# Order and guards of the first weight, K and V loads on the SP queue at the end of the paired projection products

A Trainium2 kernel in raw Bass, reviewed for correctness before it was run.

## The reference

~~~python
import math
import jax, jax.numpy as jnp
from jax import lax
import numpy as np
D_MODEL = 1024
BATCH = 1
SEQ = 2048
DEPTH = 1
CHUNK = 64
Q_BLOCK = 128
ATT_HEADS = 4
ATT_HEAD_DIM = 64
ATT_V_DIM = 2 * ATT_HEAD_DIM
ATT_QK_WIDTH = 2 * ATT_HEADS * ATT_HEAD_DIM
ATT_WIDTH = ATT_HEADS * ATT_V_DIM
CONV_WIDTH = D_MODEL // 2
CONV_K = 3
ROPE_THETA = 500000.0
ROPE_DIM = ATT_HEAD_DIM // 4
NORM_EPS = 1e-6
SUBLN_EPS = 1e-5
N_BRANCH = 2
SPLIT_SIZES = (ATT_QK_WIDTH, ATT_QK_WIDTH, ATT_WIDTH, ATT_WIDTH,
               CONV_WIDTH, CONV_WIDTH, CONV_WIDTH, CONV_WIDTH,
               D_MODEL, D_MODEL)
IN_WIDTH = sum(SPLIT_SIZES)
kernel_name = "hybrid_diffattn_shortconv_gated_block"
def rmsnorm(x, w, eps):
    xf = x.astype(jnp.float32)
    xf = xf * lax.rsqrt(jnp.mean(xf * xf, axis=-1, keepdims=True) + eps)
    return (xf * w.astype(jnp.float32)).astype(x.dtype)
def partial_rotary(t, positions):
    half = ROPE_DIM // 2
    freqs = ROPE_THETA ** (-jnp.arange(0, ROPE_DIM, 2, dtype=jnp.float32) / ROPE_DIM)
    ang = positions.astype(jnp.float32)[..., None] * freqs
    cos = jnp.cos(ang)[:, :, None, :].astype(t.dtype)
    sin = jnp.sin(ang)[:, :, None, :].astype(t.dtype)
    t1, t2, rest = t[..., :half], t[..., half:ROPE_DIM], t[..., ROPE_DIM:]
    return jnp.concatenate([t1 * cos - t2 * sin, t2 * cos + t1 * sin, rest], axis=-1)
def diff_attention(q, k, v, positions, lam):
    b, s = q.shape[0], q.shape[1]
    nb = s // Q_BLOCK
    scale = 1.0 / math.sqrt(ATT_HEAD_DIM)
    k_chunk = positions // CHUNK
    q_blocks = jnp.moveaxis(q.reshape(b, nb, Q_BLOCK, 2 * ATT_HEADS, ATT_HEAD_DIM), 1, 0)
    p_blocks = jnp.moveaxis(positions.reshape(b, nb, Q_BLOCK), 1, 0)
    def one_block(args):
        qb, pb = args
        sc = jnp.einsum('bqhd,bkhd->bhqk', qb, k,
                        preferred_element_type=jnp.float32) * scale
        mask = k_chunk[:, None, None, :] <= (pb // CHUNK)[:, None, :, None]
        sc = jnp.where(mask, sc, jnp.finfo(jnp.float32).min)
        pr = jax.nn.softmax(sc, axis=-1).reshape(b, ATT_HEADS, 2, Q_BLOCK, s)
        a = pr[:, :, 0] - lam * pr[:, :, 1]
        return jnp.einsum('bhqk,bkhe->bqhe', a.astype(v.dtype), v)
    out = lax.map(one_block, (q_blocks, p_blocks))
    return jnp.moveaxis(out, 0, 1).reshape(b, s, ATT_HEADS, ATT_V_DIM)
def short_conv(u, w):
    return lax.conv_general_dilated(u, w.astype(u.dtype), window_strides=(1,),
                                    padding=[(CONV_K - 1, 0)],
                                    dimension_numbers=('NWC', 'WIO', 'NWC'),
                                    feature_group_count=CONV_WIDTH)
def setup_inputs(seed: int = 0) -> dict:
    key = jax.random.key(seed)
    ks = jax.random.split(key, 16)
    f32 = jnp.float32
    x = jax.random.normal(ks[0], (BATCH, SEQ, D_MODEL), f32)
    positions = jnp.broadcast_to(jnp.arange(SEQ, dtype=jnp.int32)[None, :], (BATCH, SEQ))
    pre_norm_w = 1.0 + 0.02 * jax.random.normal(ks[1], (DEPTH, D_MODEL), f32)
    w_in = jax.random.normal(ks[2], (DEPTH, D_MODEL, IN_WIDTH), f32) * D_MODEL ** -0.5
    merge_bias = 0.01 * jax.random.normal(ks[3], (DEPTH, N_BRANCH, D_MODEL), f32)
    lambda_q1 = 0.1 * jax.random.normal(ks[4], (DEPTH, ATT_HEAD_DIM), f32)
    lambda_k1 = 0.1 * jax.random.normal(ks[5], (DEPTH, ATT_HEAD_DIM), f32)
    lambda_q2 = 0.1 * jax.random.normal(ks[6], (DEPTH, ATT_HEAD_DIM), f32)
    lambda_k2 = 0.1 * jax.random.normal(ks[7], (DEPTH, ATT_HEAD_DIM), f32)
    subln_w = 1.0 + 0.02 * jax.random.normal(ks[8], (DEPTH, ATT_V_DIM), f32)
    w_att_out = jax.random.normal(ks[9], (DEPTH, ATT_WIDTH, D_MODEL), f32) * ATT_WIDTH ** -0.5
    conv_w = jax.random.normal(ks[10], (DEPTH, CONV_K, 1, CONV_WIDTH), f32) * CONV_K ** -0.5
    w_conv_out = jax.random.normal(ks[11], (DEPTH, CONV_WIDTH, D_MODEL), f32) * CONV_WIDTH ** -0.5
    w_out = jax.random.normal(ks[12], (DEPTH, D_MODEL, D_MODEL), f32) * D_MODEL ** -0.5
    post_norm_w = 1.0 + 0.02 * jax.random.normal(ks[13], (DEPTH, D_MODEL), f32)
    return {"x": x, "positions": positions, "pre_norm_w": pre_norm_w, "w_in": w_in,
            "merge_bias": merge_bias, "lambda_q1": lambda_q1, "lambda_k1": lambda_k1,
            "lambda_q2": lambda_q2, "lambda_k2": lambda_k2, "subln_w": subln_w,
            "w_att_out": w_att_out, "conv_w": conv_w, "w_conv_out": w_conv_out,
            "w_out": w_out, "post_norm_w": post_norm_w}
def reference(x, positions, pre_norm_w, w_in, merge_bias, lambda_q1, lambda_k1,
              lambda_q2, lambda_k2, subln_w, w_att_out, conv_w, w_conv_out,
              w_out, post_norm_w):
    b, s, _ = x.shape
    split_idx = list(np.cumsum(SPLIT_SIZES)[:-1])
    for layer in range(DEPTH):
        lambda_init = 0.8 - 0.6 * math.exp(-0.3 * layer)
        h = rmsnorm(x, pre_norm_w[layer], NORM_EPS)
        proj = h @ w_in[layer]
        (q, k, v, z_att, gb, gc, u, z_conv, g_att, g_conv) = jnp.split(proj, split_idx, axis=-1)
        q = partial_rotary(q.reshape(b, s, 2 * ATT_HEADS, ATT_HEAD_DIM), positions)
        k = partial_rotary(k.reshape(b, s, 2 * ATT_HEADS, ATT_HEAD_DIM), positions)
        v = v.reshape(b, s, ATT_HEADS, ATT_V_DIM)
        lam = (jnp.exp(jnp.sum(lambda_q1[layer].astype(jnp.float32) * lambda_k1[layer].astype(jnp.float32)))
               - jnp.exp(jnp.sum(lambda_q2[layer].astype(jnp.float32) * lambda_k2[layer].astype(jnp.float32)))
               + lambda_init)
        att = diff_attention(q, k, v, positions, lam)
        att = rmsnorm(att, subln_w[layer], SUBLN_EPS) * (1.0 - lambda_init)
        att = att.reshape(b, s, ATT_WIDTH) * jax.nn.silu(z_att)
        y_att = att @ w_att_out[layer]
        cv = gb * short_conv(gc * u, conv_w[layer])
        y_conv = (cv * jax.nn.silu(z_conv)) @ w_conv_out[layer]
        m = (jax.nn.sigmoid(g_att + merge_bias[layer, 0]) * y_att
             + jax.nn.sigmoid(g_conv + merge_bias[layer, 1]) * y_conv)
        x = x + rmsnorm(m @ w_out[layer], post_norm_w[layer], NORM_EPS)
    return x
_drawn_inputs = setup_inputs
def setup_inputs(seed=0):
    import zlib
    import numpy as np
    out = dict(_drawn_inputs(seed))
    spreads = {}
    factors = {'merge_bias': 8.0,
     'lambda_k1': 3.875,
     'lambda_q2': 4.14,
     'subln_w': 5.938,
     'post_norm_w': 3.885}
    for name, (base, spread) in spreads.items():
        noise = np.random.default_rng([zlib.crc32(name.encode()), seed]).standard_normal(out[name].shape)
        drawn = base * np.exp(spread * noise) if base else spread * noise
        out[name] = __import__('jax').numpy.asarray(drawn.astype(out[name].dtype))
    for name, factor in factors.items():
        out[name] = (out[name] * factor).astype(out[name].dtype)
    return out
~~~

## The kernel before

This version failed with a data race:

~~~text
RaceCondition: Single-core race (core 0)
WRITE(w0) without proper synchronization with prior op READ(a_op2) which is PE instruction #3322, but this WRITE is only synchronized with PE instructions through #3320. The current op is SDMA packets on HWDGE queue of SP (qSPDynamicHW) engines 0,1,2,3,4,5,6,7,8,9,10,11,12,13,14,15 (#354 on engine 0).
Prior Instruction I-7167 :  PE Matmult out=[dt.float32@bank2_set:[[512, 128], [1, 512]]] in=[dt.float32r@ht2_set+4608:[[8192, 128], [1, 512]], dt.float32r@a_op2_set:[[1024, 128], [1, 128]]] start_tensor_calc=False stop_tensor_calc=False tile_size=(128, 128) tile_position=(0, 0) 
Current Instruction I-695 :  SP DMACopy wait:S[proj_done]>=178 out=[dt.float32@w0_set:[[2048, 128], [1024, 2], [1, 512]]] in=[dt.float32@split_s_set+2621440:[[1024, 256], [1, 1], [1, 512]]] queue=qSPDynamicHW mode=Copy oob_is_err=True cce_op=AluOpType.bypass single_packet=False ant_dge_precooked=False  update:S[unit_w0]+=16
~~~

Parts that the change does not touch are left out, as marked.

~~~python
from contextlib import ExitStack
import numpy as np
import concourse.bass as bass
import concourse.mybir as mybir
from concourse.alu_op_type import AluOpType as ALU
ACT = mybir.ActivationFunctionType
F32 = mybir.dt.float32
F32R = mybir.dt.float32r
I32 = mybir.dt.int32
AX_X = mybir.AxisListType.X
P = 128
D = 1024
S = 2048
KT = D // P
CHUNK_SHIFT = 6
VH = 4
SH = 2 * VH
HD = 64
VD = 128
WIDTH = 512
ROPE = HD // 4
HALF = ROPE // 2
REST = HD - ROPE
THETA = 500000.0
EPS = 1e-6
SUB_EPS = 1e-5
LAMBDA_INIT = 0.8 - 0.6
SCALE = HD ** -0.5
MASKED = -1e30
LOWEST = -3e38
BLK = 512
NB = S // BLK
NT = S // P
QPB = BLK // P
QK_TILES = 8
Z_TILES = 4
CONV_TILES = 16
GATE_TILES = 16
N_TILES = QK_TILES + Z_TILES + CONV_TILES + GATE_TILES
# ... lines 40 to 42 left out
LINE = QK_TILES + Z_TILES + CONV_TILES
CONV_P = Z_TILES
QK_P = CONV_P + CONV_TILES
PIECES = GATE_TILES + KT
QK_ORDER = (0, 1, 4, 5, 2, 3, 6, 7)
GATE_PAIRS = 4
LINE_PAIRS = LINE // 2 + GATE_PAIRS
PAIR_ORDER = (0, 1, 2, 3, 12, 10, 4, 5, 13, 11, 6, 7, 14, 8, 9, 15, 16, 17)
ONE_PAIR = ("P1", "P5", "P6", "P7", "P2", "P4", "P3")
FIRST_TWO = ("P1", "P2", "P5", "P6", "P7", "P4", "P3")
LAST_TWO = ("P1", "P5", "P6", "P7", "P4", "P2", "P3")
X, Y = LINE_PAIRS - 2, LINE_PAIRS - 1
PRODUCTS = ([(q, x) for x in FIRST_TWO for q in (0, 1)] + [(q, x) for q in range(2, X) for x in ONE_PAIR]
            + [(q, x) for x in LAST_TWO for q in (X, Y)])
POS = {qx: i for i, qx in enumerate(PRODUCTS)}
S_SUMS = ("S1", "S2", "S3", "S4")
S_POS = {qx: i for i, qx in enumerate(
    [(q, x) for x in S_SUMS for q in (0, 1)] + [(q, x) for q in range(2, X) for x in S_SUMS]
    + [(q, x) for x in S_SUMS for q in (X, Y)])}
SUM_POS = {qx: i for i, qx in enumerate(
# ... lines 63 to 65 left out
A_SLOTS = 6
def tile(q, x):
    return 2 * PAIR_ORDER[q] + x
def product_at(i):
    return 2 * LINE + i + 1
def split_at(i):
# ... lines 72 to 74 left out
SEQ = ([(p, b) for p in range(LINE) for b in (0, 1)]
# ... lines 76 to 78 left out
AT = {pb: i for i, pb in enumerate(SEQ)}
H_ORDER = (2, 0, 1, 3)
FIRST_PAIR_P = QK_P + 4
SLOTS = 14
TURN = (6.28125, 0.00193500518798828125, 3.01991693e-07)
ROUND = 1.5 * 2 ** 23
PI_BELOW = 3.1415925
TILES = VH * NT
PAIRS = TILES // 2
QB = 2 * P
UNIT = [(bb, g) for bb in range(NB) for g in range(0 if H_ORDER[bb] < 2 else 2 * GATE_PAIRS, GATE_TILES)]
UNITS = len(UNIT)
FIRST_G = [min(g for b, g in UNIT if b == bb) for bb in range(NB)]
PER_UNIT = 3 * KT
LEAD = 2 * PER_UNIT
K_IN, V_IN, Q_IN = 2 * 16, 16, 4 * 16
RING = 5
WO_ORDER = (4, 5, 7, 0, 1, 2, 3, 6)
WO_AT = ((0, 1), (2, 3), (4,), (5,), (6,), (7,), (), ())
WO_KEPT = 3
USES = 2 * KT + 2 * QPB
# ... lines 100 to 147 left out
class Plan:
# ... lines 149 to 171 left out
    def keys(self, G):
        return P * (self.tile(G)[1] + 1) if self.causal else S
# ... lines 174 to 224 left out
def build(nc, t):
    with ExitStack() as whole:
        def sem(name):
            return whole.enter_context(nc.semaphore(name))
        def held(name, shape, dt=F32, ctx=whole):
            return ctx.enter_context(nc.sbuf_tensor(name, shape, dt))
        def scratch(name, shape):
            return nc.dram_tensor(name, shape, F32, kind="Internal").ap()
        bank = [whole.enter_context(nc.psum_tensor(f"bank{i}", [P, 512], F32)) for i in range(8)]
# ... lines 234 to 414 left out
        piece_stored = [sem(f"piece_stored{i}") for i in range(2)]
        proj_done, dve_done = sem("proj_done"), sem("dve_done")
        hi_done, sig_done = sem("hi_done"), sem("sig_done")
        rot_cos, rot_sin, rot_sum = sem("rot_cos"), sem("rot_sin"), sem("rot_sum")
# ... lines 419 to 457 left out
        def by_plan(eng, attend):
            eng.wait_ge(flag_ready, 1)
            causal = eng.value_load(causal_flag[0:1, 0:1], min_val=0, max_val=1)
            with eng.If(causal == 1):
                attend(Plan(True))
            with eng.Else():
                attend(Plan(False))
        def by_heads(i):
            return stage[i % 4][:].rearrange("p s n -> p (s n)").rearrange("p (h s e) -> p h s e", h=VH, s=2)
# ... lines 467 to 476 left out
        def formed(eng, p, b):
            q, side = PAIR_ORDER.index(p // 2), p % 2
            if b < 2:
                eng.wait_ge(proj_done, AT[p, b] + 1)
            elif (side, b) == (0, 2):
                eng.wait_ge(proj_done, product_at(POS[q, "P2"]))
            elif (side, b) == (1, 3):
                eng.wait_ge(sum_done, SUM_POS[q, "C22"] + 1)
# ... lines 485 to 491 left out
        def a_source(i):
            q, x = PRODUCTS[i]
            if x in ("P1", "P2", "P4"):
                return half_of(raw_pair[q % 2][x == "P4"], 0 if x == "P1" else 1)
            return (s_3 if x == "P7" else s_124)[q % 2][:].rearrange("p (k c) -> p k c", c=P)
# ... lines 497 to 502 left out
        T_SUMS, T_ORDER = (3, 1, 2, 4), (1, 2, 3, 4)
# ... lines 504 to 512 left out
        def _(sp):
# ... lines 514 to 557 left out
                    sp.wait_ge(table_stored, 48)
                else:
                    sp.wait_ge(piece_lo_done, q - 1)
                if q < GATE_TILES:
                    sp.dma_start(piece_raw[q % 2][:], t["w_in"][(G0 + q) * P:(G0 + q + 1) * P, :]
                                 ).then_inc(piece_loaded[q % 2], 32)
                else:
                    ms = slice((q - GATE_TILES) * P, (q - GATE_TILES + 1) * P)
                    for half, name in enumerate(("w_att_out", "w_conv_out")):
                        sp.dma_start(piece_raw[q % 2][:, half * 512:half * 512 + 512].rearrange("p (k c) -> p k c", c=P),
                                     t[name][:, ms].rearrange("(k p) c -> p k c", p=P)).then_inc(piece_loaded[q % 2], 16)
            def store_piece(q):
                sp.wait_ge(piece_lo_done, q + 1)
                sp.dma_start(split_s[q], piece[q % 2][:].bitcast(F32)).then_inc(piece_stored[q % 2], 16)
            def load_half_pair(q, x):
                if q == 0:
                    sp.wait_ge(w_lo_done, LINE - 2 + x + 5)
                    sp.wait_ge(w_hi_done, LINE - 2 + x + 5)
                elif q == 1:
                    sp.wait_ge(ht_stored, 16 * 2 * (NB - 1))
                    sp.wait_ge(t_sum, 8)
                else:
                    sp.wait_ge(s_sum, S_POS[q - 2, "S4"] + 1)
                    sp.wait_ge(w_lo_done, split_at(max(POS[q - 2, y] for y in ("P1", "P2", "P4"))))
                n = tile_of(tile(q, x))
                sp.dma_start(raw_pair[q % 2][x][:], t["w_in"][n * P:(n + 1) * P, :]).then_inc(raw_loaded[q % 2], 16)
            def load_tables(half):
                cs = slice(half * S // 2, (half + 1) * S // 2)
                sp.dma_start(cos_t[:], rope_s[0, :, cs]).then_inc(table_in, 16)
                sp.dma_start(sin_t[:], rope_s[1, :, cs]).then_inc(table_in, 16)
            def before_tile(p):
                if 4 <= p + 2 < LINE:
                    load_tile(p + 2)
                if 1 <= p <= 2 * (NB - 1):
                    i, h = divmod(p - 1, 2)
                    sp.dma_start(ht_s[i][:, 4 * h:4 * h + 4], ht[H_ORDER[i + 1]][:, 4 * h:4 * h + 4].bitcast(F32)
                                 ).then_inc(ht_stored, 16)
                if p == LINE - 2:
                    for q in (0, 1):
                        for x in range(2):
                            load_half_pair(q, x)
                if p == CONV_P:
                    sp.wait_ge(table_sin, 2)
                    sp.dma_start(rope_s[0], cos_z[:]).then_inc(table_stored, 16)
                    sp.dma_start(rope_s[1], sin_z[:]).then_inc(table_stored, 16)
                    sp.wait_ge(chunk_step, 4)
                    sp.dma_start(chunk_s, kc_z[0:1, :]).then_inc(table_stored, 16)
                if p == CONV_P + 1:
                    load_piece(0)
                    load_piece(1)
                if p == QK_P - 1:
                    load_tables(0)
            def store_block(p, b):
                kind, j = kind_of(p), place_of(p)
                st = stage_at(p, b)
                cs = slice(b * BLK, (b + 1) * BLK)
                if kind == "conv" and j != 3:
                    return
                sp.wait_ge(dve_done, done_at(p, b))
                if kind == "z":
                    sp.dma_start(z_s[p * P:(p + 1) * P, cs], stage[st][:, 0, :]).then_inc(stored[st], 16)
                elif kind == "gate":
                    sp.dma_start(gate_s[(p - LINE) * P:(p - LINE + 1) * P, cs], stage[st][:, 0, :]
                                 ).then_inc(stored[st], 16)
                elif kind == "conv":
                    c0 = (p - CONV_P) // 4 * P
                    sp.dma_start(cv_s[:, c0:c0 + P, cs].rearrange("s p e -> p s e"), stage[st][:]
                                 ).then_inc(stored[st], 16)
                elif j:
                    for lo, hi, row in segments(j):
                        sp.dma_start(qk_s[tile_of(p) // 4, :, row:row + hi - lo, cs].rearrange("s p e -> p s e"),
                                     stage[st][lo:hi]).then_inc(stored[st], 16)
                else:
                    for half in range(2):
                        rows = qk_s[tile_of(p) // 4, half, :, cs].rearrange("(h r) n -> h r n", r=HD)
                        for a in range(2):
                            sp.dma_start(rows[:, a * HALF:(a + 1) * HALF, :], stage[st][a * HD:(a + 1) * HD, half, :]
                                         ).then_inc(stored[st], 16)
            for p in range(LINE):
                qa, qb = pieces_at(p)
                before_tile(p)
                if qa is not None:
                    store_piece(qa)
                    if qa + 2 < PIECES:
                        load_piece(qa + 2)
                for b in range(2):
                    store_block(p, b)
                if qb is not None:
                    store_piece(qb)
                    if qb + 2 < PIECES:
                        load_piece(qb + 2)
            def load_k(plan, pair, c):
                i = plan.slot(pair * NT, c)
                for half in range(2):
                    sp.dma_start(k_sl[i][half * HD:(half + 1) * HD].bitcast(F32),
                                 qk_s[1, half, pair * P:(pair + 1) * P, c:c + BLK].rearrange("(h j) n -> j h n", h=2)
                                 ).then_inc(k_loaded[i], 16)
            def load_v(plan, pair, c):
                i = plan.slot(pair * NT, c)
                sp.dma_start(v_sl[i][:].bitcast(F32), v_s[pair, :, c // P:c // P + QPB]).then_inc(v_loaded[i], 16)
            def load_q(plan, B):
                pair, ti = plan.tile(2 * B)
                qs = slice(ti // 2 * QB, ti // 2 * QB + QB)
                for half in range(2):
                    for at in (0, HD):
                        sp.dma_start(q_st[B % 2][at:at + HD, half].bitcast(F32),
                                     qk_s[0, half, pair * P:(pair + 1) * P, qs].rearrange("(h j) n -> j h n", h=2)
                                     ).then_inc(q_loaded[B % 2], 16)
            def load_unit(u, half=None):
                if u >= 4:
                    if half:
                        sp.wait_ge(unit_done, u - 1)
                    else:
                        sp.wait_ge(unit_half, u - 1)
                for x in range(2) if half is None else (half,):
                    sp.dma_start(unit_weights(u)[:, :, 4 * x:4 * x + 4].bitcast(F32),
                                 split_s[UNIT[u][1]].rearrange("p s (k c) -> p s k c", k=KT)[:, :, 4 * x:4 * x + 4]
                                 ).then_inc(first_in[u] if u < 2 else unit_w[2 * (u % 2) + x], 16)
            for q in (0, 1):
                store_block(tile(q, 0), 2)
            for q in (2, 3):
                for x in range(2):
                    load_half_pair(q, x)
            for b, x in ((3, 1), (2, 1)):
                for q in (0, 1):
                    store_block(tile(q, x), b)
            for x in range(2):
                load_half_pair(4, x)
            for q in (0, 1):
                store_block(tile(q, 0), 3)
            for q in range(2, X):
                if q == 2:
                    sp.wait_ge(ht_lo_done, 2 * NT + 16)
                    load_tables(1)
                for x in range(2):
                    store_block(tile(q, x), 2)
                if q + 3 < LINE_PAIRS:
                    for x in range(2):
                        load_half_pair(q + 3, x)
                for x in range(2):
                    store_block(tile(q, x), 3)
            sp.wait_ge(proj_done, product_at(POS[Y, "P5"]))
            for i, s_ in enumerate(stored):
                sp.wait_ge(s_, 16 * stored_to(FIRST_PAIR_P, i))
            sp.wait_ge(table_stored, 48)
            sp.dma_start(kc[:], chunk_s.to_broadcast([P, S])).then_inc(kc_in, 16)
            load_q(Plan(True), 0)
            load_q(Plan(True), 1)
            sp.wait_ge(proj_done, product_at(POS[Y, "P6"]))
            load_k(Plan(True), 0, 0)
            sp.wait_ge(proj_done, product_at(POS[Y, "P7"]))
            load_unit(0)
            load_unit(1)
            for c in range(BLK, S, BLK):
                load_k(Plan(True), 0, c)
            sp.wait_ge(proj_done, product_at(POS[X, "P2"] - 1))
            load_unit(2)
            load_v(Plan(True), 0, 0)
            sp.wait_ge(proj_done, product_at(POS[X, "P3"] - 1))
            load_unit(3)
            for c in range(BLK, S, BLK):
                load_v(Plan(True), 0, c)
            def store_gate(u):
                bb, g = UNIT[u]
                sp.wait_ge(gate_out, u + 1)
                c0 = H_ORDER[bb] * BLK
                sp.dma_start(gate_s[g * P:(g + 1) * P, c0:c0 + BLK], gate_st[u % 2][:]
                             ).then_inc(gate_stored[u % 2], 16)
            def load_h(bb, k):
                sp.dma_start(h_slot(bb, k).bitcast(F32), ht_s[bb - 1][:, k]).then_inc(ht_in[k // 2], 16)
            def store_att(plan, B):
                pair, ti = plan.tile(2 * B)
                sp.wait_ge(o_lo_done, B + 1)
                sp.dma_start(att_s[:, pair * VD:(pair + 1) * VD, ti // 2 * QB:ti // 2 * QB + QB]
                             .rearrange("s p e -> p s e"), o_st[B % 2][:]).then_inc(att_stored[B % 2], 16)
            def load_branch(n, k):
                b = NB - 1 - n
                src = (att_s, cv_s)[k // 4]
                sp.dma_start(br[k][:].bitcast(F32),
                             src[:, k % 4 * P:(k % 4 + 1) * P, b * BLK:(b + 1) * BLK].rearrange("s p n -> p s n")
                             ).then_inc(br_in[k // 4], 16)
            def load_wa(m):
                sp.dma_start(wa[m][:].bitcast(F32), split_s[GATE_TILES + m].rearrange("p s (k c) -> p s k c", k=KT)
                             ).then_inc(wa_in[wa_group(m)], 16)
            def load_wo(i):
                k = WO_ORDER[i]
                sp.dma_start(wo_raw[k][:], t["w_out"][k * P:(k + 1) * P, :]
                             ).then_inc(wo_kept if i < WO_KEPT else wo_in[i - WO_KEPT], 16)
            def ring_load(n, i):
                b = NB - 1 - n
                place = ring_at(n, i)
                g = n * USES + i - RING
                if g >= 0:
                    was_n, was = divmod(g, USES)
                    if was >= 2 * KT:
                        sp.wait_ge(y_stored[place], 16 * rows_before(n, i))
                    elif was % 2:
                        sp.wait_ge(m_sum, was_n * KT + was // 2 + 1)
                    else:
                        sp.wait_ge(m_lo_done, was_n * KT + was // 2 + 1)
                if i < 2 * KT:
                    r0 = (i % 2) * D + (i // 2) * P
                    src = gate_s[r0:r0 + P, b * BLK:(b + 1) * BLK]
                else:
                    r0 = b * BLK + (i - 2 * KT) // 2 * P
                    src = t["x"][r0:r0 + P, (i % 2) * 512:(i % 2) * 512 + 512]
                sp.dma_start(ring[place][:], src).then_inc(ring_loaded[place], 16)
            def gates(part):
                for x in range(part[0], part[1]):
                    u, i = divmod(x, PER_UNIT)
                    bb, g = UNIT[u]
                    at = g - FIRST_G[bb]
                    if g == GATE_TILES - 1 and i == 5 and bb < NB - 1:
                        sp.wait_ge(ht_free, bb + 1)
                        for k in (6, 7):
                            load_h(bb + 1, k)
                    if i == PER_UNIT // 2 - 1 and 4 <= u + 2 < UNITS:
                        load_unit(u + 2, 0)
                    if i == PER_UNIT - 1:
                        if 4 <= u + 2 < UNITS:
                            load_unit(u + 2, 1)
                        if u >= 1:
                            store_gate(u - 1)
                        if u == 1:
                            for x, s_ in enumerate(stored):
                                sp.wait_ge(s_, 16 * stored_in_all(x))
                        if 1 <= at <= 6 and bb < NB - 1:
                            load_h(bb + 1, at - 1)
                        if bb == NB - 1 and at in (1, 3, 5):
                            load_wa(at // 2)
            def attend(plan):
                gates((0, LEAD))
                for R in plan.rounds:
                    G = R + 1
                    pair = G // NT
                    if G % 2 == 0 and 2 <= G < TILES - 2:
                        sp.wait_ge(qk_done, 2 * plan.before(G))
                        load_q(plan, G // 2 + 1)
                    if R >= 5 and R % 2 == 1 and R <= TILES + 3:
                        store_att(plan, (R - 5) // 2)
                    if R % 2 == 0 and 2 <= R <= TILES:
                        B = R // 2 - 1
                        if B >= 2:
                            sp.wait_ge(o_gated, B - 1)
                        pr, ti = plan.tile(2 * B)
                        sp.dma_start(z_in[B % 2][:], z_s[pr * VD:(pr + 1) * VD, ti // 2 * QB:ti // 2 * QB + QB]
                                     ).then_inc(z_loaded[B % 2], 16)
                    if R % 2 == 1 and 3 <= R <= TILES + 1:
                        B = (R - 3) // 2
                        gone = [c // BLK for c in range(0, S, BLK)
                                if plan.last_use(2 * B, c) or plan.last_use(2 * B + 1, c)]
                        if gone:
                            sp.wait_ge(pv_done, B + 1)
                        if gone and 2 * B >= TILES - NT:
                            for s_ in att_stored:
                                sp.wait_ge(s_, 16 * NT // 2)
                        for c in gone:
                            if 2 * B < TILES - NT:
                                load_v(plan, 2 * B // NT + 1, plan.next_keys(2 * B, c * BLK))
                            elif c:
                                load_branch(0, (None, 1, 0, 7)[c])
                            if c == 1 and 2 * B >= TILES - NT:
                                for s_ in att_stored:
                                    sp.wait_ge(s_, 16 * (PAIRS - NT // 2 + 2) // 2)
                                load_branch(0, 2)
                                load_branch(0, 3)
                                if not plan.causal:
                                    load_wa(3)
                    if plan.causal:
                        if TILES - 6 <= R < TILES - 6 + WO_KEPT:
                            load_wo(R - TILES + 6)
                        if R == TILES - 2:
                            load_wa(3)
                    for turn, score, value, part in plan.round(R):
                        gates(part)
                        if score and plan.last_use(G, score[0]):
                            c = score[0] // BLK
                            if pair < VH - 1:
                                sp.wait_ge(qk_done, 2 * (plan.before(G) + c + 1))
                                load_k(plan, pair + 1, plan.next_keys(G, score[0]))
                            elif c:
                                sp.wait_ge(qk_done, 2 * (plan.before(G) + c + 1))
                                load_branch(0, 7 - c)
                sp.wait_ge(qk_done, 2 * plan.before(TILES))
                for s_ in gate_stored:
                    sp.wait_ge(s_, 16 * (UNITS - 6) // 2)
                for i in range(2):
                    ring_load(0, i)
                if not plan.causal:
                    sp.wait_ge(pv_done, PAIRS)
                    for i in range(WO_KEPT):
                        load_wo(i)
                for i in range(2, 4):
                    ring_load(0, i)
                store_gate(UNITS - 1)
                sp.wait_ge(pv_done, PAIRS)
                ring_load(0, 4)
                sp.wait_ge(unit_done, UNITS)
                load_wa(4)
                for s_ in att_stored:
                    sp.wait_ge(s_, 16 * PAIRS // 2)
                load_wo(3)
                load_wo(4)
            by_plan(sp, attend)
            def store_rows(n, o):
                sp.wait_ge(f_out, n * 8 + (o + 1))
                r0 = (NB - 1 - n) * BLK + o // 2 * P
                place = ring_at(n, 2 * KT + o)
                sp.dma_start(t["out"][r0:r0 + P, (o % 2) * 512:(o % 2) * 512 + 512],
                             ring[place][:]).then_inc(y_stored[place], 16)
            for s_ in gate_stored:
                sp.wait_ge(s_, 16 * UNITS // 2)
            for i in range(RING, 2 * KT):
                ring_load(0, i)
                if i in (6, 8, 10):
                    load_wa(i // 2 + 2)
                    load_wo(i // 2 + 2)
                elif i == 12:
# ... lines 876 to 895 left out
        def _(pool):
# ... lines 897 to 937 left out
            def s_sums(q, x):
# ... lines 939 to 941 left out
                if x == "S1":
                    pool.wait_ge(raw_loaded[q % 2], pair_in(q))
                    if q >= 2:
                        pool.wait_ge(w_lo_done, split_at(POS[q - 2, "P3"]))
                    nc.gpsimd.tensor_tensor(out, a21, a22, ALU.add).then_inc(s_sum, 1)
                elif x == "S3":
                    if q >= 2:
                        pool.wait_ge(w_lo_done, split_at(POS[q - 2, "P7"]))
                    nc.gpsimd.tensor_tensor(out, a11, a21, ALU.subtract).then_inc(s_sum, 1)
                elif x == "S2":
                    pool.wait_ge(w_lo_done, split_at(POS[q, "P5"]))
                    nc.gpsimd.tensor_tensor(out, out, a11, ALU.subtract).then_inc(s_sum, 1)
                else:
                    pool.wait_ge(w_lo_done, split_at(POS[q, "P6"]))
                    nc.gpsimd.tensor_tensor(out, a12, out, ALU.subtract).then_inc(s_sum, 1)
            for x in ("S1", "S2"):
# ... lines 958 to 968 left out
            for x in S_SUMS:
                for q in (X, Y):
                    s_sums(q, x)
            pool.wait_ge(proj_done, product_at(len(PRODUCTS) - 1))
            nc.gpsimd.memset(zeros[:], 0.0).then_inc(fills_ready, 1)
            nc.gpsimd.memset(eps_fill[:], VD * SUB_EPS).then_inc(fills_ready, 1)
            def attend(plan):
# ... lines 976 to 978 left out
                for G in range(TILES):
                    for i, (c, wide) in enumerate(plan.chunks(G)):
# ... lines 981 to 984 left out
                        nc.gpsimd.tensor_scalar(mask[m % 2][:, 0:wide], kc[:, c:c + wide],
                                                qc[:, plan.tile(G)[1]:plan.tile(G)[1] + 1],
# ... lines 987 to 995 left out
        def _(pe):
            def split_product(out, left, right, start=True, stop=True):
                nc.tensor.matmul(out, left[0], right[0], start=start, stop=False)
                nc.tensor.matmul(out, left[0], right[1], start=False, stop=False)
# ... lines 1000 to 1028 left out
            for p in range(LINE):
                pe.wait_ge(w_hi_done, p + 5)
                pe.wait_ge(w_lo_done, p + 5)
                for b in range(2):
                    pe.wait_ge(dve_done, done_at(p - 2, b) if p >= 2 else NT - NB + (b + 1))
                    for k in range(KT):
                        mm = split_product(bank[bank_at(p, b)][:], (w[p % 2][:, 0, k, :], w[p % 2][:, 1, k, :]),
                                           (ht[b][:, k, 0, :], ht[b][:, k, 1, :]), k == 0, k == KT - 1)
                    mm.then_inc(proj_done, 1)
            def product(i):
                q, x = PRODUCTS[i]
# ... lines 1040 to 1042 left out
                if x == "P1":
                    out, right = bank[base + 2], ht[2][:, 0:4]
                    if q >= 2:
                        pe.wait_ge(dve_done, done_at(tile(q - 2, 0), 2))
                elif x == "P2":
                    out, right = bank[base + 2], ht[2][:, 4:8]
                    pe.wait_ge(p1_out, q + 1)
                elif x == "P5":
                    out, right = bank[base + 3], ht[0][:, 0:4]
                    if q >= 2:
                        pe.wait_ge(dve_done, done_at(tile(q - 2, 0), 3))
                elif x == "P3":
                    out, right = bank[base + 3], ht[3][:, 4:8]
                    pe.wait_ge(sum_done, SUM_POS[q, "C22"] + 1)
# ... lines 1057 to 1065 left out
                for k in range(4):
                    if q == 0 and x in ("P5", "P6", "P7", "P4"):
                        pe.wait_ge(ht_lo_done, 2 * NT + 4 * T_ORDER.index({"P5": 1, "P6": 2, "P7": 3, "P4": 4}[x]) + k + 1)
                    adds = x in ("P2", "P3")
                    hi, lo = a_slot(i)[:, 0, k, :], a_slot(i)[:, 1, k, :]
                    nc.tensor.matmul(out[:], hi, right[:, k, 0, :], start=k == 0 and not adds, stop=False,
                                     skip_group_check=adds)
                    nc.tensor.matmul(out[:], hi, right[:, k, 1, :], start=False, stop=False, skip_group_check=adds)
                    mm = nc.tensor.matmul(out[:], lo, right[:, k, 0, :], start=False, stop=k == 3,
                                          skip_group_check=adds)
                mm.then_inc(proj_done, 1)
            for i in range(len(PRODUCTS)):
                product(i)
            score_bank = (0, 1, 4)
            def attend(plan):
                def score(G, c, wide, h):
                    ti = plan.tile(G)[1]
# ... lines 1083 to 1091 left out
                    qs = slice(ti % 2 * P, ti % 2 * P + P)
                    nc.tensor.matmul(out, q_st[G // 2 % 2][:, 0, h, qs], k, start=True, stop=False)
                    nc.tensor.matmul(out, q_st[G // 2 % 2][:, 1, h, qs], k, start=False, stop=True
                                     ).then_inc(qk_done, 1)
                def turn(G, c, wide):
# ... lines 1097 to 1105 left out
                def values(G, c, wide):
                    B = G // 2
# ... lines 1108 to 1118 left out
                    if c == 0:
                        step(0, 0, True, False)
                    for k in range(max(c // P, 1), (c + wide) // P):
                        for x in range(3):
                            step(k, x, False, False)
                    if (c + wide) // P - 1 == last:
                        step(0, 1, False, False)
                        step(0, 2, False, True).then_inc(pv_done, 1)
                def square_sums(B):
                    pe.wait_ge(sq_done, B + 1)
                    if B:
                        pe.wait_ge(ln_done, B)
                    pe.wait_ge(es_ready, 2 * (B + 1))
                    nc.tensor.matmul(bank[7][:, QB:2 * QB], ones[:], o_sq[:], start=True, stop=False)
                    for i in range(2):
                        q0 = QB + plan.tile(2 * B + i)[1] % 2 * P
# ... lines 1135 to 1219 left out
        def _(act):
# ... lines 1221 to 1253 left out
            def tile_w(p):
                if p >= 2:
                    act.wait_ge(proj_done, (p - 1) * 2)
                act.wait_ge(raw_loaded[p % 2], 16 * (p // 2 + 1))
                nc.scalar.activation(w[p % 2][:, 0], raw[p % 2][:].rearrange("p (k c) -> p k c", k=KT), ACT.Copy
# ... lines 1259 to 1315 left out
            def split_a(i):
                if i >= len(PRODUCTS):
                    return
                q, x = PRODUCTS[i]
                if x in ("P1", "P2", "P4"):
                    act.wait_ge(raw_loaded[q % 2], pair_in(q))
                else:
                    act.wait_ge(s_sum, S_POS[q, {"P5": "S1", "P6": "S2", "P7": "S3", "P3": "S4"}[x]] + 1)
                if i >= A_SLOTS:
                    act.wait_ge(proj_done, product_at(i - A_SLOTS))
                elif i >= 2:
                    act.wait_ge(proj_done, (LINE - 2 + i // 2) * 2)
                else:
                    act.wait_ge(ht_stored, 16 * 2 * (NB - 1))
                    act.wait_ge(t_sum, 8)
                nc.scalar.activation(a_slot(i)[:, 0], a_source(i), ACT.Copy).then_inc(w_hi_done, 1)
            def split_t(x):
                for k in range(4):
                    act.wait_ge(t_sum, 4 * T_SUMS.index(x) + k + 1)
                    act.wait_ge(proj_done, AT[LINE - 1, (x - 1) // 2] + 1)
                    if k == 0:
                        act.wait_ge(ht_stored, 16 * 2 * (NB - 1))
                    nc.scalar.activation(t_place(x, k)[:, 0], t_source(x, k), ACT.Copy).then_inc(ht_hi_done, 1)
            def take_p1(q):
                act.wait_ge(proj_done, product_at(POS[q, "P1"]))
                if q >= 2:
                    act.wait_ge(sum_done, SUM_POS[q - 2, "U2"] + 1)
# ... lines 1343 to 1380 left out
            for q in range(2, X):
                i = POS[q, ONE_PAIR[0]] + A_SLOTS
                for j in range(5):
                    split_a(i + j)
# ... lines 1385 to 1391 left out
                put_out(tile(q, 1), 3)
            i = POS[X, LAST_TWO[0]] + A_SLOTS
            for j in range(4):
                split_a(i + j)
# ... lines 1396 to 1416 left out
            def attend(plan):
# ... lines 1418 to 1422 left out
                def at_split(G, c, wide):
# ... lines 1424 to 1426 left out
                    q0 = plan.tile(G)[1] % 2 * P
# ... lines 1428 to 1505 left out
        def _(dve):
# ... lines 1507 to 1700 left out
            def form_u2(q):
                dve.wait_ge(p1_out, q + 1)
                dve.wait_ge(proj_done, product_at(POS[q, "P6"]))
                if q >= 2:
                    dve.wait_ge(sum_done, SUM_POS[q - 2, "C12"] + 1)
# ... lines 1706 to 1708 left out
            def form_u3(q):
                dve.wait_ge(sum_done, SUM_POS[q, "U2"] + 1)
                dve.wait_ge(proj_done, product_at(POS[q, "P7"]))
                if q >= 2:
                    dve.wait_ge(sum_done, SUM_POS[q - 2, "C21"] + 1)
                nc.vector.tensor_tensor(u3[q % 2][:], bank[4 * (q % 2) + 1][:], u2[q % 2][:], ALU.add
                                        ).then_inc(sum_done, 1)
            def form_c22(q):
                dve.wait_ge(sum_done, SUM_POS[q, "U3"] + 1)
                dve.wait_ge(proj_done, product_at(POS[q, "P5"]))
                nc.vector.tensor_tensor(bank[4 * (q % 2) + 1][:], bank[4 * (q % 2) + 3][:], u3[q % 2][:], ALU.add
                                        ).then_inc(sum_done, 1)
            def form_c21(q):
                dve.wait_ge(sum_done, SUM_POS[q, "U3"] + 1)
                dve.wait_ge(proj_done, product_at(POS[q, "P4"]))
                nc.vector.tensor_tensor(bank[4 * (q % 2)][:], bank[4 * (q % 2)][:], u3[q % 2][:], ALU.add
                                        ).then_inc(sum_done, 1)
            def form_c12(q):
                dve.wait_ge(proj_done, product_at(POS[q, "P3"]))
                nc.vector.tensor_tensor(bank[4 * (q % 2) + 3][:], bank[4 * (q % 2) + 3][:], u2[q % 2][:], ALU.add
                                        ).then_inc(sum_done, 1)
# ... lines 1730 to 1779 left out
            for q in range(2, X):
                i = POS[q, ONE_PAIR[0]] + A_SLOTS
                form_u2(q)
                for j in range(3):
# ... lines 1784 to 1795 left out
                put_out(tile(q, 1), 3)
            i = POS[X, LAST_TWO[0]] + A_SLOTS
            for j in range(4):
                split_a(i + j)
# ... lines 1800 to 1824 left out
            def attend(plan):
# ... lines 1826 to 1861 left out
                def at_split(G, c, wide):
                    o = plan.before(G) + c // BLK
                    q0 = plan.tile(G)[1] % 2 * P
# ... lines 1865 to 1952 left out
def kernel(**inputs):
# ... lines 1954 to 1960 left out
    rope = np.stack([np.tile(freq, 2 * SH), np.repeat(np.float32([1, -1]), HD)], axis=1)
# ... lines 1962 to 1974 left out
    for name, value in arrays.items():
        value = np.ascontiguousarray(value)
        feed[f"in_{name}"] = value
        tensors[name] = nc.dram_tensor(f"in_{name}", value.shape, mybir.dt.from_np(value.dtype),
                                       kind="ExternalInput").ap()
    tensors["out"] = nc.dram_tensor("out_0", (S, D), F32, kind="ExternalOutput").ap()
# ... lines 1981 to 1984 left out
~~~

## The change

While the last two pairs of the Strassen-style projection products finish, the SP queue already fetches what the gate units and the attention need first. The change makes the loads of units 2 and 3 wait for the products that last read the operand slots beneath their weight buffers, `P2` and `P3` of pair `Y`. The first V chunk moves ahead of those waits, and the other V chunks go between the two unit loads, so the queue still has work while the products end.

~~~diff
--- before.py
+++ after.py
@@ -709,15 +709,15 @@
             load_unit(0)
             load_unit(1)
             for c in range(BLK, S, BLK):
                 load_k(Plan(True), 0, c)
-            sp.wait_ge(proj_done, product_at(POS[X, "P2"] - 1))
+            load_v(Plan(True), 0, 0)
+            sp.wait_ge(proj_done, product_at(POS[Y, "P2"]))
             load_unit(2)
-            load_v(Plan(True), 0, 0)
-            sp.wait_ge(proj_done, product_at(POS[X, "P3"] - 1))
-            load_unit(3)
             for c in range(BLK, S, BLK):
                 load_v(Plan(True), 0, c)
+            sp.wait_ge(proj_done, product_at(POS[Y, "P3"]))
+            load_unit(3)
             def store_gate(u):
                 bb, g = UNIT[u]
                 sp.wait_ge(gate_out, u + 1)
                 c0 = H_ORDER[bb] * BLK
~~~

## The check

The check is the build for the chip, then a run in the instruction-level simulator with its race detector on. The run must end, and the outputs must be finite and agree with the reference within bounds. The ways it can end:

A. it passes
B. a data race: two accesses to the same memory (SBUF, PSUM or DRAM) that nothing orders, a PSUM bank conflict among them
C. a semaphore race: a wait that different increments can meet, or an increment or clear that is not ordered with a wait and can change what the wait sees
D. deadlock or hang: instructions wait on each other for ever, whether the build finds the cycle, the simulator stops, or the run times out
E. NaN or inf turns up in an output or on the way
F. wrong values: finite, but they differ from the reference by more than the check allows
G. a read of memory that was never written or still holds another tile's data, or an access out of bounds
H. the build refuses the kernel: no space, an operand or instruction that the hardware rules do not allow, or a check of the builder such as low-precision accumulation
I. the chip stops the program with an error

## The review, before the run

**Positions.** `LINE` is 28, so `product_at(i)` is 57+i. There are 18 pairs, X=16 and Y=17, and 126 products. The last 14 run in `LAST_TWO` order, X before Y:

- P1: 112, 113
- P5: 114, 115
- P6: 116, 117
- P7: 118, 119
- P4: 120, 121
- P2: 122, 123
- P3: 124, 125

The old wait was `product_at(121)` = 178, which matches the report. The unordered read is `ht2+4608` (k=4, low half) into bank 2 through `a_op2`. That is P2 of X, index 122, and 122 mod 6 = 2, so slots cycle modulo `A_SLOTS`.

**w0 and w1.** In `split_a`, slots 2 and 3 wait for `(LINE - 2 + i // 2) * 2` = 54, the end of tile 26, which used `w[0]`. Slots 4 and 5 wait for 56, the end of tile 27, which used `w[1]`. So `w0` appears to lie over slots 2 and 3, and `w1` over slots 4 and 5.

- The last readers of `w0` are 122 and 123. `product_at(POS[Y, "P2"])` = 180 covers both. Closed.
- The last readers of `w1` are 124 and 125. `product_at(POS[Y, "P3"])` = 182 covers both. Closed.
- The ACT and DVE writes of those slots precede the PE reads through `w_hi_done` and `w_lo_done`, so the order carries over.

**Counts and hang.** `proj_done` reaches 56+126 = 182, so the largest wait can be met. No visible guard of the last products needs an SP instruction issued after these waits. The shown guards use `dve_done`, `p1_out`, `sum_done` and the split counters. Each load's semaphore and increment are unchanged, so no consumer threshold moves.

**V chunks 1 to 3.** They waited for 180 before and wait for 180 now. No change.

**V chunk 0.** This load became earlier. It used to stand behind 178, all of P4. It is now issued after the K loop, where the last guard is `product_at(POS[Y, "P7"])` = 176. Products 120 and 121 may still be running or not yet begun. The load is safe only if `v_sl[0]` touches nothing that P4 reads. The allocations are not shown, so the layout must be inferred.

- P5 reads `ht[0][:, 0:4]`. `split_t` ties T1 and T2 to block 0 and T3 and T4 to block 1. This suggests four 16 KiB areas, released in the order P5, P6, P7, P4.
- The loads follow that order. After P5 come `kc` (8 KiB) and two `q_st` (4 KiB each), 16 KiB in all. K is four slots of 4 KiB, starting after P6. The first two units take 2×8 KiB after P7.
- The remaining area is T4. Four V slots of about 4 KiB fill it exactly, and V used to start just after P4.
- `ht[2]` stays for the gates. The 64 KiB of `ht[0]` and `ht[1]` then match `kc`, q, K, two units and V.

If so, the DMA into `v_sl[0]` overwrites part of T4 while P4 of X or Y reads it, with nothing between 176 and 178 to order them. The same holds if `v_sl[0]` lies on slots 0 or 1, which P4 also uses (120 and 121 mod 6). If it lies on memory released by P7 or earlier, the move is harmless. That the other V chunks stayed behind a later wait is mild evidence for a separate place for chunk 0.

**Data in DRAM.** The wait over `stored`, earlier on the same queue, is unchanged, so moving the load within these lines does not outrun `v_s`.

**Shapes and numerics.** No shape, dtype or arithmetic changes. The previous run stopped at `load_unit(2)`, so nothing after that point has been confirmed by it.

**Least trust.** `load_v(Plan(True), 0, 0)`, now guarded only by P7 of Y. A wait for `product_at(POS[Y, "P4"])` before it would close the doubt.

Chances: A 0.31, B 0.57, C 0.02, D 0.03, E 0.01, F 0.03, G 0.02, H 0.005, I 0.005.

Forecast: B.

## The result

The version failed with a data race.

~~~text
RaceCondition: Single-core race (core 0)
WRITE(v_sl0) without proper synchronization with prior op READ(ht1) which is PE instruction #3314, but this WRITE is only synchronized with PE instructions through #3296. The current op is SDMA packets on HWDGE queue of SP (qSPDynamicHW) engines 0,1,2,3,4,5,6,7,8,9,10,11,12,13,14,15 (#354 on engine 0).
Prior Instruction I-7156 :  PE Matmult out=[dt.float32@bank4_set:[[512, 128], [1, 512]]] in=[dt.float32r@ht1_set+5120:[[8192, 128], [1, 512]], dt.float32r@a_op1_set+640:[[1024, 128], [1, 128]]] start_tensor_calc=False stop_tensor_calc=False tile_size=(128, 128) tile_position=(0, 0) 
Current Instruction I-694 :  SP DMACopy out=[dt.float32@v_sl0_set:[[1024, 128], [1, 1024]]] in=[dt.float32@v_s_set:[[4096, 128], [1, 1024]]] queue=qSPDynamicHW mode=Copy oob_is_err=True cce_op=AluOpType.bypass single_packet=False ant_dge_precooked=True  update:S[v_loaded0]+=16
~~~

## The repair

A later version passed the same check. Against the failing version:

~~~diff
--- before.py
+++ after.py
@@ -704,18 +704,19 @@
             load_q(Plan(True), 0)
             load_q(Plan(True), 1)
             sp.wait_ge(proj_done, product_at(POS[Y, "P6"]))
             load_k(Plan(True), 0, 0)
             sp.wait_ge(proj_done, product_at(POS[Y, "P7"]))
             load_unit(0)
             load_unit(1)
             for c in range(BLK, S, BLK):
                 load_k(Plan(True), 0, c)
+            sp.wait_ge(proj_done, product_at(POS[Y, "P4"]))
             load_v(Plan(True), 0, 0)
             sp.wait_ge(proj_done, product_at(POS[Y, "P2"]))
             load_unit(2)
             for c in range(BLK, S, BLK):
                 load_v(Plan(True), 0, c)
             sp.wait_ge(proj_done, product_at(POS[Y, "P3"]))
             load_unit(3)
             def store_gate(u):
                 bb, g = UNIT[u]
~~~

## Why

**The fault.** The change moved `load_v(Plan(True), 0, 0)` above the only wait that had covered it.

- Before the change, the load came after `sp.wait_ge(proj_done, product_at(POS[X, "P2"] - 1))`. `POS[X, "P2"]` is 122 and `product_at(i)` is 57+i, so that wait was for 178, which includes product 121, P4 of Y.
- After the change, the last `proj_done` wait ahead of the load is `sp.wait_ge(proj_done, product_at(POS[Y, "P7"]))`, which is 57+119 = 176. The loads of units 0 and 1 and of the other K chunks lie between, and they add no wait on the products.
- Products 120 and 121, P4 of X and of Y, are therefore unordered with the write to `v_sl0`.

**The tool's numbers.** Each product issues 12 matmuls: four values of `k`, three matmuls each. The earlier run tied `proj_done>=178` to PE instructions "through #3320". Two products fewer is 24 instructions fewer, which gives the "#3296" of this run for 176.

The instruction named is #3314, the 18th after #3296. Twelve belong to P4 of X, so it is the sixth matmul of P4 of Y: `k` = 1, the one that takes `lo` and `right[:, k, 0, :]`. The operands agree:

- `a_op1_set+640` is 512 for the low half plus 128 for `k` = 1, in slot 121 mod 6 = 1.
- `ht1_set+5120` is 5×1024, the high half of block 5. That is the second block of the four that P4 reads in the back half of `ht[1]`.
- `bank4` is the bank of the odd pair that `form_c21` reads after P4.

So the memory of `v_sl0` overlaps the T4 operand. T4 may still be read when `proj_done` is known to have reached only 176.

**The repair.** It adds one line, `sp.wait_ge(proj_done, product_at(POS[Y, "P4"]))`, before the load. This is 57+121 = 178. P4 of Y is the later of the two P4 products, and `mm.then_inc(proj_done, 1)` sits on its last matmul, so the wait covers all 24 matmuls of the two. It restores the threshold that the load had before the change. This is a cure: the write can no longer be issued until the readers have finished.

The change's other new waits have nothing to do with this fault. The wait for `POS[Y, "P2"]` (180) before `load_unit(2)` answers the earlier `w0` report. This failing run stopped at I-694, in front of that load in code order, so it does not show the `w0` race gone. The repaired run, which passed, does. V chunks 1 to 3 waited for 180 before the change and still do.

**Not settled.**

- The allocations are not printed, so how much of `ht1` lies under `v_sl0` is not known.
- Whether the other V slots also lie over T4 is not known.
- Whether unit 3 needed its wait raised from 180 to 182 was never run apart. The slot guards in `split_a` suggest that it did.

## On a chip

It could do harm on a chip: the Trainium skill's "Trainium Architecture — The Big Picture" page says that the engines run in parallel and synchronize only through semaphores, and no semaphore makes this DMA wait for the matmuls still to read those bytes. If V data landed first, P4 would multiply by it and the wrong sums could reach the outputs through `form_c21`. Whether the DMA would in fact arrive that early was not measured.

## The review in hindsight

The review was right in the letter and in the place. The deciding step was "This load became earlier. It used to stand behind 178, all of P4", followed by the size count that put four V slots in the area of T4. The tool's operand, `ht1_set+5120` read by P4 of Y, confirms that layout at least in part, and the wait the review proposed is the line the repair added.

The other route it offered, an overlap of `v_sl[0]` with slots 0 or 1, is not what the tool named.

One weakness is real. It took "That the other V chunks stayed behind a later wait" as mild evidence that chunk 0 lay somewhere separate, and it left 0.31 on a pass. Those chunks kept the threshold of 180 that they already had, so their place says nothing about chunk 0. The old order of releases, with `kc` and q after P5, K after P6, the units after P7 and V after P4, was the stronger evidence.

## What to carry to other kernels

When a load is moved above a wait, work out the last threshold still ahead of it on its queue and list every reader and writer of its memory between the old number and the new one. A wait may guard several loads for different reasons: here 178 was too early for unit 2 and just right for the first V chunk, so raising it for one and moving the other above it left the other with only 176. Where buffers share memory under different names, find every engine and DMA that may still read or write the older name, and check that the load waits for each.
